# A change to a kernel

A Trainium2 kernel in raw Bass. Each change is traced through the code before it is run; then its result is given, and at the end why.

## The inputs

From the reference program:

~~~python
D_MODEL = 1024
BATCH = 1
SEQ = 256
DEPTH = 2
GRID_W = 64
CTX_LEN = 256
N_MIXERS = 4
Q_BLOCK = 128
ROPE_BASE = 10000.0
EPS = 1e-6
ADA_CHUNKS = 6
RET_HEADS = 4
RET_DK = D_MODEL // RET_HEADS
RET_DV = 2 * RET_DK
RET_CHUNK = 128
DIFF_HEADS = 8
DIFF_DH = D_MODEL // (2 * DIFF_HEADS)
DIFF_DV = 2 * DIFF_DH
NA_HEADS = 16
NA_DH = D_MODEL // NA_HEADS
NA_WIN_H = 8
NA_WIN_W = 16
MLA_HEADS = 16
MLA_Q_RANK = 256
MLA_KV_RANK = 128
MLA_NOPE = 64
MLA_ROPE = 32
MLA_V = 64
MLA_QK = MLA_NOPE + MLA_ROPE
FFN_HIDDEN = -(-8 * D_MODEL // (3 * 256)) * 256
CHUNK = 64
D_FF = 4096
LN_EPS = 1e-5
NORM_EPS = 1e-6
H_A = 4
DK_A = 128
DV_A = 128
CONV_K = 4
A_QK = H_A * DK_A
A_V = H_A * DV_A
H_B = 4
D_B = 128
B_PREV = 8
REL_CLIP = 128
B_W = H_B * D_B
H_C = 8
HKV_C = 2
G_C = H_C // HKV_C
D_C = 64
WINDOW = 128
C_PREV = WINDOW // CHUNK
C_Q = H_C * D_C
C_KV = HKV_C * D_C
N_BRANCH = 3
IN_SPLITS = (A_QK, A_QK, A_V, H_A, H_A, A_V, B_W, B_W, B_W, C_Q, C_KV, C_KV)
D_IN = sum(IN_SPLITS)
def setup_inputs(seed=0):
    out = dict(first_inputs(seed))
    for name, value in second_inputs(seed + 1).items():
        if name != "x":
            out[name + "_2"] = value
    return out
def setup_inputs(seed=0):
    import zlib
    import numpy as np
    out = dict(_drawn_inputs(seed))
    spreads = {}
    factors = {'ret_norm_g': 8.0,
     'diff_q_norm_g': 8.0,
     'diff_k_norm_g': 8.0,
     'diff_lambda': 8.0,
     'diff_subln_g': 25.116,
     'b_in_2': 8.0,
     'a_log_2': 4.779,
     'gdn_norm_g_2': 44.279,
     'rel_bias_2': 29.55,
     'sinks_2': 30.62,
     'b_gate_2': 8.0}
    for name, (base, spread) in spreads.items():
        noise = np.random.default_rng([zlib.crc32(name.encode()), seed]).standard_normal(out[name].shape)
        drawn = base * np.exp(spread * noise) if base else spread * noise
        out[name] = jnp.asarray(drawn.astype(out[name].dtype))
    for name, factor in factors.items():
        out[name] = (out[name] * factor).astype(out[name].dtype)
    return out
~~~

## The kernel

This version passes the check below. Parts that the changes do not touch are left out, as marked.

~~~python
import math
from contextlib import ExitStack
import numpy as np
import concourse.bass as bass
from concourse import mybir
F32 = mybir.dt.float32
F32R = mybir.dt.float32r
ALU = mybir.AluOpType
ACT = mybir.ActivationFunctionType
AX = mybir.AxisListType.X
P = 128
D = 1024
DC = D // P
T = 256
TT = 2 * T
CTX, LAT = slice(0, T), slice(T, TT)
# ... lines 17 to 19 left out
FFN_B = 22
FF_B = 32
# ... lines 22 to 25 left out
RAW, SPLIT = 4, 2
# ... lines 27 to 42 left out
    for name, tiles, groups in phases:
# ... lines 44 to 55 left out
def build(nc, ws, xt, col1, row1, col2, row2, relb, cst, ret_cst, ret_dist, c64, crow, aw, out):
    KB = 1024
    base = -(-nc.sbuf_base // 64) * 64
    def at(name, shape, kb, dtype=F32):
        return nc.alloc_sbuf_tensor_at(name, shape, dtype, offset=base + int(kb * KB) // 32 * 32)
    raw = at("raw", [P, RAW, 16, P], 0)
    w_lo = at("w_lo", [P, RAW, 16, P], 0, F32R)
    w_hi = at("w_hi", [P, SPLIT, 16, P], 32, F32R)
    X = at("X", [P, DC, TT], 48)
    h_hi = at("h_hi", [P, DC, TT], 64, F32R)
# ... lines 66 to 71 stand in the diff
    bandC = at("bandC", [P, 2, T], 93)
    cs = at("cs", [P, 6, P], 96)
    ident, ones, ones64, rot_ret, rot_diff, swap64 = (cs[:, i, :] for i in range(6))
# ... lines 75 to 83 left out
    small = at("small", [P, 16], 103.4)
# ... lines 85 to 87 left out
    AR = 106
# ... lines 89 to 95 left out
    V = at("V", [P, RET_H, 4, TT], AR + 32)
# ... lines 97 to 101 left out
    att = at("att", [P, 2, 6, T], AR + 84)
    nrm = at("nrm", [P, 2, TT], AR + 96)
    y_hi = at("y_hi", [P, 16, TT], AR + 32, F32R)
    y_lo = at("y_lo", [P, 16, TT], AR, F32R)
    gs = at("gs", [P, 2, TT], AR + 84)
# ... lines 107 to 112 stand in the diff
    unused = at("unused", [P, D], 99, mybir.dt.bfloat16)
    QK1 = at("QK1", [P, 12, TT], AR)
    V1 = at("V1", [P, 4, D], AR + 24)
# ... lines 116 to 121 left out
    dtmp = at("dtmp", [P, 2, 2, T], AR + 76)
    SO1 = at("SO1", [P, 2, T], AR + 80)
    RO1 = at("RO1", [P, 2, T], AR + 82)
    d_hi = at("d_hi", [P, DC, T], AR + 84, F32R)
    d_lo = at("d_lo", [P, DC, T], AR + 92, F32R)
# ... lines 127 to 134 stand in the diff
    CV = at("CV", [P, 12, T], AR + 48)
    za = at("za", [P, 4, T], AR + 60)
    QKVp = at("QKVp", [P, 12, T + 3], AR + 64)
# ... lines 138 to 178 left out
    with ExitStack() as ctx:
        ps = ctx.enter_context(nc.psum_tensor("ps", [P, 8, 512], F32))
        def sem(name):
            return ctx.enter_context(nc.semaphore(name))
        raw_full = [sem(f"raw_full{s}") for s in range(RAW)]
        (hi_done, lo_done, tile_used, sums_taken, mod_ready, tables_in, params_in, layer_used,
         x_in, silu_c_ready, operand_ready, silu_ready) = map(sem, (
            "hi_done", "lo_done", "tile_used", "sums_taken", "mod_ready", "tables_in", "params_in",
            "layer_used", "x_in", "silu_c_ready", "operand_ready", "silu_ready"))
        (mean_ready, sq_ready, square_sum, std_ready, scaled, normed, lgam_exp, lgam_one,
         lgam_ln, decays_exp, decays_ready, lgam_ready) = map(sem, (
            "mean_ready", "sq_ready", "square_sum", "std_ready", "scaled", "normed",
            "lgam_exp", "lgam_one", "lgam_ln", "decays_exp", "decays_ready", "lgam_ready"))
        (rot_ready, rot_taken, att_ready, att_decayed, ho_ready, ho_var, ho_std, ho_normed, ho_turned, ho_copied,
         ada_taken) = map(sem, (
            "rot_ready", "rot_taken", "att_ready", "att_decayed", "ho_ready", "ho_var", "ho_std", "ho_normed",
            "ho_turned", "ho_copied", "ada_taken"))
        (lam_dot, lam_exp, qk_ready, qk_sq, qk_sums, qk_sums_taken, qk_std, drot_ready, drot_taken,
         s_ready, s_max, s_exp, s_prob, s_turned, s_copied, so_ready, so_taken, so_sq, so_sum, so_var,
         so_std) = map(sem, (
            "lam_dot", "lam_exp", "qk_ready", "qk_sq", "qk_sums", "qk_sums_taken", "qk_std", "drot_ready", "drot_taken", "s_ready", "s_max", "s_exp", "s_prob", "s_turned", "s_copied", "so_ready",
            "so_taken", "so_sq", "so_sum", "so_var", "so_std"))
        (kswap_ready, kswap_taken, conv_silu, n_sq, n_sum, n_var, n_std,
         b_s, b_max, b_exp, b_prob, b_turned, b_copied, b_o, b_taken, bias_ready) = map(sem, (
# ... lines 203 to 205 left out
        (g_mid, g_lin, g_exp, g_ln, g_rate, gd_ready, gd_sums, gd_taken, gd_exp, gd_turned,
         gd_diff, gd_decay, gd_kk, inv_ready, inv_p, inv_pc, inv_done, inv_next, uw_ready,
         uw_taken, sc_w, sc_v, sc_s, sc_next, go_sq, go_sum, go_var, go_std, out_done) = map(sem, (
# ... lines 209 to 212 left out
        waits_passed, ada_turned, cond_ready, cols_in, tables_ready, consts_in = map(sem, ("waits_passed", "ada_turned", "cond_ready", "cols_in", "tables_ready", "consts_in"))
        go_copied, block_ready = map(sem, ("go_copied", "block_ready"))
        (kc_in, za_in, conv_qk, conv_v, ba_in, ba_twice, gates_ready, k_taken, v_turned, v_taken) = map(sem, (
            "kc_in", "za_in", "conv_qk", "conv_v", "ba_in", "ba_twice", "gates_ready", "k_taken", "v_turned",
            "v_taken"))
        uu_ready = sem("uu_ready")
        half_done = sem("half_done")
        part_done, x_ready, hi_half, ln_var, first_hi, sq_added, x_added = map(sem, (
# ... lines 221 to 226 stand in the diff
            "logit_in", "dist_in", "lam_in", "band_in", "mod_scaled", "lgam_abs", "za_ready",
            "centred"))
        block = ctx.enter_context(nc.Block())
        def tiles(phase, layer, eng, body, first=0, count=None, per=4):
            n0, _, total = PH[phase]
            count = total - first if count is None else count
            turns = count // per
            done = 0
            if turns > 1:
                with eng.Fori(0, turns) as i:
                    for u in range(per):
                        body(i, u, n0 + first + u, i * (per // 4) + layer * (NL // 4))
                done = turns * per
            for u in range(done, count):
                body(0, u, n0 + first + u, layer * (NL // 4))
# ... lines 242 to 244 left out
        FFN_IN_ADA = [2, 1] * 11
        FFN_OUT_ADA = [2, 2, 2, 2, 2, 2, 2, 1, 0, 0, 0]
# ... lines 247 to 253 left out
        def group(phase, layer, g):
            return layer * GL + g + PH[phase][1]
        def raw_slot(s):
            return s % RAW
        def pair(phase, g):
            return 2 * ((PH[phase][1] + g) % 2)
# ... lines 260 to 262 left out
        def bank(phase, g):
            g += PH[phase][1]
            return 2 * (g % 2) + g // 2 % 2
        @block.sync
        def _(sp):
# ... lines 268 to 277 left out
            sp.dma_start(out, X[:, :, LAT]).then_inc(out_done, 16)
            sp.wait_ge(out_done, 16)
        @block.gpsimd
        def _(pool):
# ... lines 282 to 293 left out
            pool.wait_ge(sums_taken, group("ffn_out0", 0, 2) + 2)
# ... lines 295 to 297 left out
            pool.wait_ge(sums_taken, group("ffn_out1", 0, 2) + 2)
# ... lines 299 to 317 left out
        def _(pe):
            mm = nc.tensor.matmul
            def pass_wait():
                pe.sem_inc(waits_passed)
            def product(out_, blk, s, rhs_hi, rhs_lo, start, stop):
# ... lines 323 to 328 stand in the diff
                return mm(out_, x_lo, w_hi[:, s % SPLIT, blk], start=False, stop=stop)
            def wait_tile(s, turn):
                pe.wait_ge(lo_done, turn * 4 + s + 1)
            def wide(phase, layer, rhs_hi, rhs_lo, width, first=0, count=None, ring=False, blocks=None, early=None):
                if width == T and not ring:
                    pe.wait_ge(sums_taken, group(phase, layer, first + 2))
                    pass_wait()
                def body(i, u, s, turn):
                    wait_tile(s, turn)
                    ahead = 1 if width == TT else -1
                    pe.wait_ge(sums_taken, group(phase, layer, i * 4 + first + u + ahead))
                    b = pair(phase, first + u) if width == TT else bank(phase, first + u)
                    o = [ps[:, b + mi, 0:TT] if width == TT else ps[:, b, mi * T:(mi + 1) * T] for mi in range(2)]
                    if blocks is not None and first + u == 0:
                        for c in range(DC):
                            pe.wait_ge(block_ready, blocks + c + 1)
                            pass_wait()
                            for mi in range(2):
                                ins = product(o[mi], mi * DC + c, s, rhs_hi[:, c, :], rhs_lo[:, c, :],
                                              c == 0 and (mi == 0 or width == TT),
                                              c == DC - 1 and (mi == 1 or width == TT))
                    else:
                        for mi in range(2):
                            if mi and early is not None:
                                early(first + u)
                            for c in range(DC):
                                ins = product(o[mi], mi * DC + c, s, rhs_hi[:, c, :], rhs_lo[:, c, :], c == 0, c == DC - 1)
                    ins.then_inc(tile_used, 1)
                tiles(phase, layer, pe, body, first, count, per=4 if early is None else 16)
            def values(phase, layer, x_hi, x_lo, nblk, first, count, after=None):
                def body(i, u, s, turn):
                    wait_tile(s, turn)
                    pe.wait_ge(sums_taken, group(phase, layer, i * 4 + first + u + (1 if nblk == 4 else -1)))
                    b = pair(phase, first + u) if nblk == 4 else bank(phase, first + u)
                    for kb in range(nblk):
                        o = ps[:, b + kb // 2, (kb % 2) * T:(kb % 2 + 1) * T].rearrange("p (a b) -> p a b", b=P)
                        for c in range(DC):
                            tok = slice(kb * P, kb * P + P)
                            ins = product_rows(o, slice(c, 16, DC), s, x_hi[:, c, tok], x_lo[:, c, tok],
                                               c == 0, c == DC - 1)
                    ins.then_inc(tile_used, 1)
                    if after is not None:
                        after(u)
                tiles(phase, layer, pe, body, first, count, per=4 if after is None else 16)
            def deep(phase, layer, rhs_hi, rhs_lo, width, parts, complete, early=None):
                def body(i, u, s, turn):
                    wait_tile(s, turn)
                    q = u % parts
                    if q == 0:
                        pe.wait_ge(sums_taken, group(phase, layer, u // parts + 1))
# ... lines 379 to 412 stand in the diff
                tiles(phase, 0, pe, body(0), 0, 1)
                tiles(phase, 0, pe, body(1), 1, 8)
                tiles(phase, 0, pe, body(9), 9, 1)
                tiles(phase, 0, pe, last, 10, 1)
            def squares(q, cols, some, sq, bank_=5):
                width = cols.stop - cols.start
                for c in some:
                    pe.wait_ge(sq_ready, q * DC + c + 1)
                    pass_wait()
# ... lines 422 to 424 left out
            def added_squares(q, width, sq, number):
                pe.wait_ge(sq_added, number)
                pass_wait()
# ... lines 428 to 434 left out
            def centre(q):
                pe.wait_ge(x_added, q - 3)
                pass_wait()
                block_sums(lambda c: SQ_LAT[:, c, :], (6, 7)).then_inc(mean_ready, 1)
            def layer_norm(q, phase, layer, start=True):
                added_squares(q, T, SQ_LAT, q - 1)
                pe.wait_ge(sums_taken, group(phase, layer, 4) + 2)
                pass_wait()
# ... lines 443 to 458 left out
            def ada_rows_raw(t, bank_):
                pe.wait_ge(raw_full[raw_slot(t)], 16 * (t // RAW + 1))
# ... lines 461 to 485 left out
            pe.wait_ge(operand_ready, 1)
# ... lines 487 to 497 left out
            def ret_scores(h, part):
                if part == 0 and h:
                    pe.wait_ge(att_decayed, h)
                for kb in range(3 * part, 3 * part + 3):
                    own, cols = (kb, LAT) if kb < 4 else (kb - 4, CTX)
# ... lines 503 to 700 left out
            head_sums(3)
            pe.wait_ge(operand_ready, 6)
# ... lines 703 to 720 stand in the diff
                layer_norm(layer * 3 + 4, "ff1_out", layer)
                wide("w_in", layer, l_hi, l_lo, T, 0, 4, blocks=layer * 3 * DC + 5 * DC)
                have(2)
                wide("w_in", layer, l_hi, l_lo, T, 4, 8, ring=True)
                values("w_in", layer, l_hi, l_lo, 2, 12, 2)
                wide("w_in", layer, l_hi, l_lo, T, 14, 2, ring=True)
                def key_value(i, u, s, turn):
                    wait_tile(s, turn)
                    pe.wait_ge(sums_taken, group("w_in", layer, 15))
# ... lines 730 to 739 left out
                def rates(i, u, s, turn):
                    wait_tile(s, turn)
                    pe.wait_ge(sums_taken, group("w_in", layer, 16))
# ... lines 743 to 750 left out
                pass_wait()
# ... lines 752 to 755 left out
                def weights():
                    turn = layer * (NL // 4)
                    for k in range(12):
                        s = PH["w_gate"][0] + k
                        b = low_bank("w_gate", k)
                        for j in range(2 * DC):
                            if j == 0:
                                wait_tile(s, turn)
                                pe.wait_ge(sums_taken, group("w_gate", layer, k + (1 if k else 2)))
# ... lines 765 to 770 left out
                    for u in range(4):
                        s = PH["w_br"][0] + u
                        br = u // 2 + 1
                        for j in range(16):
                            if j == 0:
                                wait_tile(s, turn)
                            if j % 8 == 0:
                                pe.wait_ge(sums_taken, group("w_br", layer, 2 * u + j // 8 + 1))
# ... lines 779 to 792 left out
                pass_wait()
                mm(ps[:, 2, 0:T], swap64, kc[:, 0, :], start=True, stop=True).then_inc(kswap_ready, 1)
                pe.wait_ge(ba_in, layer + 1)
                pass_wait()
# ... lines 797 to 880 left out
                for lv in range(6):
# ... lines 882 to 901 left out
                    if lv == 3:
                        pe.wait_ge(k_taken, layer + 1)
                        pass_wait()
# ... lines 905 to 908 left out
                pass_wait()
# ... lines 910 to 920 left out
                for n in range(4):
                    if n:
                        pe.wait_ge(sc_next, layer * 3 + n)
                        pass_wait()
# ... lines 925 to 930 left out
                    pass_wait()
# ... lines 932 to 936 left out
                    if n == 0:
                        pe.wait_ge(uw_taken, layer + 1)
                        pass_wait()
# ... lines 940 to 953 left out
                pass_wait()
# ... lines 955 to 958 left out
                def branch(i, u, s, turn):
                    wait_tile(s, turn)
                    for half in range(2):
                        g = 2 * (u + 4) + half
                        pe.wait_ge(sums_taken, group("w_br", layer, g + 1))
# ... lines 964 to 970 left out
                tiles("w_br", layer, pe, branch, 4, 2)
                have(4)
                def mixer_sums(u):
                    if u == 2:
                        centre(layer * 3 + 5)
                    elif u == 3:
                        pe.wait_ge(sums_taken, group("w_out", layer, 3) + 2)
                        pass_wait()
# ... lines 979 to 987 stand in the diff
        def _(act):
            fn = nc.scalar.activation
            def split_hi(s, turn):
                act.wait_ge(raw_full[raw_slot(s)], turn * 16 + 16 * (s // 4 + 1))
                act.wait_ge(tile_used, turn * 4 + s + 1)
                nc.scalar.copy(w_hi[:, s % SPLIT], raw[:, raw_slot(s)]).then_inc(hi_done, 1)
            def only_split(phase, layer, first=0, count=None, per=4):
                tiles(phase, layer, act, lambda i, u, s, turn: split_hi(s + SPLIT, turn), first, count, per)
# ... lines 996 to 1001 left out
            def next_hi(q, s, turn, half):
                if half == 0:
                    act.wait_ge(raw_full[raw_slot(s)], turn * 16 + 16 * (s // 4 + 1))
# ... lines 1005 to 1007 left out
            def squares(q, cols, some, sq):
                for c in some:
                    fn(sq[:, c, 0:cols.stop - cols.start], X[:, c, cols], ACT.Square).then_inc(sq_ready, 1)
            def scales(q, cols, gains, hi, sq=None):
                for c in range(DC):
# ... lines 1013 to 1017 left out
                    nc.scalar.copy(hi[:, c, :], v).then_inc(normed, 1)
            def rms_root(q, width, bank_=5):
# ... lines 1020 to 1022 left out
                fn(rr[:, 0:width], rr[:, 0:width], ACT.Exp, scale=-0.5).then_inc(std_ready, 1)
            def layer_norm(q, phase, layer, gains):
                s, turn = PH[phase][0] + PH[phase][2] - 1 + SPLIT, layer * (NL // 4)
                next_hi(q, s, turn, 0)
                act.wait_ge(sums_taken, group(phase, layer, 4) + 2)
# ... lines 1028 to 1034 left out
            def ada_gains(layer, which, parts):
                def of(c):
                    return [(part, (mod[:, layer, 8 * (which + 1) + c, j:j + 1], mod[:, layer, 8 * which + c, j:j + 1]))
                            for part, j in parts]
# ... lines 1039 to 1042 left out
                    return [(slice(0, T), (cols2[:, g + c:g + c + 1], cols2[:, b + c:b + c + 1]))]
                return of
            def swiglu(phase, layer, dst, width, number):
# ... lines 1046 to 1058 stand in the diff
            fn(silu_c[:], cols1[:, C_COND:C_COND + 16].rearrange("p (a b) -> p a b", b=2), ACT.Silu
               ).then_inc(silu_c_ready, 1)
            def ada_hi(t, used, count):
                act.wait_ge(raw_full[raw_slot(t)], 16 * (t // RAW + 1))
                if used:
                    act.wait_ge(tile_used, used + SPLIT)
                nc.scalar.copy(w_hi[:, t % SPLIT], raw[:, raw_slot(t)]).then_inc(hi_done, count)
# ... lines 1066 to 1081 left out
            for c in range(DC):
# ... lines 1083 to 1087 left out
                else:
                    act.drain()
                    nc.scalar.copy(h_hi[:, c, :], SQ[:, c, :]).then_inc(normed, 2)
# ... lines 1091 to 1093 left out
            def next_aT(many):
                for _ in range(many):
                    n = next(aT_count)
                    if n >= 2:
                        act.wait_ge(aT_used, n - 1)
                    act.dma_start(aT[:, n % 2], aw[n]).then_inc(aT_full[n % 2], 16)
            act.wait_ge(c_rows_in, 16)
            fn(c_rows[:], c_rows[:], ACT.Silu).then_inc(c_rows_ready, 1)
# ... lines 1102 to 1104 left out
            fn(small[:, 0:8], small[:, 0:8], ACT.Exp).then_inc(lgam_exp, 1)
            act.wait_ge(lgam_one, 1)
            fn(small[:, 8:16], rr[:, 0:8], ACT.Ln).then_inc(lgam_ln, 1)
# ... lines 1108 to 1147 left out
            def split_ada(phase, plan):
                def body(i, u, s, turn):
                    split_hi(s + SPLIT, turn)
                    next_aT(plan[u + 1])
# ... lines 1152 to 1252 left out
            act.wait_ge(sums_taken, group("diff_out", 0, 3) + 2)
            squares(3, LAT, range(6), SQ_LAT)
            last = PH["diff_out"][0] + 3 + SPLIT
            next_hi(3, last, 0, 0)
            act.wait_ge(sums_taken, group("diff_out", 0, 4) + 2)
            squares(3, LAT, range(6, DC), SQ_LAT)
            next_hi(3, last, 0, 1)
# ... lines 1260 to 1273 stand in the diff
                    only_split(phase, layer, 0, 13)
                    act.wait_ge(centred, q - 3)
                    squares(q, LAT, range(6), SQ_LAT)
# ... lines 1277 to 1280 left out
                def in_split(i, u, s, turn):
                    if u == 15:
                        n = s + SPLIT
                        act.wait_ge(raw_full[raw_slot(n)], turn * 16 + 16 * (n // 4 + 1))
                        act.wait_ge(tile_used, turn * 4 + n + 1)
                        nc.scalar.copy(w_hi[:, n % SPLIT, 0:DC, 0:8], raw[:, raw_slot(n), 0:DC, 0:8]).then_inc(hi_done, 1)
                    else:
                        split_hi(s + SPLIT, turn)
                    if u == 9:
                        act.wait_ge(za_in, layer + 1)
                        fn(za[:], za[:], ACT.Silu).then_inc(za_ready, 1)
# ... lines 1292 to 1296 left out
                    elif u == 16:
                        act.wait_ge(conv_v, layer + 1)
                        fn(CV[:, 8:12], CV[:, 8:12], ACT.Silu).then_inc(conv_silu, 1)
# ... lines 1300 to 1304 left out
                def gate_out(k, function):
# ... lines 1306 to 1308 left out
                    act.wait_ge(sums_taken, group("w_gate", layer, k + 2))
                    for mi in range(2):
                        blk = (2 * k + 8 + mi) % 24
# ... lines 1312 to 1374 left out
                squares(layer * 3 + 5, LAT, range(4), SQ_LAT)
                only_split("w_out", layer, 2, 1)
# ... lines 1377 to 1383 stand in the diff
        def _(dve):
            tt, ts, stt, copy = (nc.vector.tensor_tensor, nc.vector.tensor_scalar, nc.vector.scalar_tensor_tensor,
                                 nc.vector.tensor_copy)
            def split_lo(s, turn):
                dve.wait_ge(hi_done, turn * 4 + s + 1)
                tt(w_lo[:, raw_slot(s)], raw[:, raw_slot(s)], w_hi[:, s % SPLIT].bitcast(F32), ALU.subtract
                   ).then_inc(lo_done, 1)
# ... lines 1391 to 1411 left out
            def each(phase, layer, take, first=0, count=None, per=4, split_first=False, ada=None):
                def body(i, u, s, turn):
                    if split_first:
                        split_lo(s + SPLIT, turn)
                    dve.wait_ge(tile_used, turn * 4 + s + 1 + SPLIT)
                    take(i, u)
                    if not split_first:
                        split_lo(s + SPLIT, turn)
                    if ada is not None:
                        ada_halves(ada[u])
                tiles(phase, layer, dve, body, first, count, per if ada is None else 32)
            def halves(hi, lo, src):
                copy(hi, src)
                dve.drain()
                return tt(lo, src, hi.bitcast(F32), ALU.subtract)
# ... lines 1427 to 1436 left out
            def lo_part(q, c, lo, hi, v):
                dve.wait_ge(normed, q * DC + c + 1)
                tt(lo[:, c, :], v, hi[:, c, :].bitcast(F32), ALU.subtract).then_inc(block_ready, 1)
            def norm(q, cols, hi, lo, sq, then=None):
                width = cols.stop - cols.start
                dve.wait_ge(std_ready, q + 1)
                for c in range(DC + 2):
                    if c < DC:
                        tt(sq[:, c, 0:width], X[:, c, cols], rr[:, 0:width], ALU.mult).then_inc(scaled, 1)
# ... lines 1446 to 1448 left out
                copy(small[:, 15:16], small[:, 14:15]).then_inc(operand_ready, 1)
            def add_squares(q, width, sq):
# ... lines 1451 to 1455 left out
                tt(sq[:, 0, 0:width], sq[:, 0, 0:width], sq[:, 1, 0:width], ALU.add).then_inc(sq_added, 1)
# ... lines 1457 to 1469 left out
            def layer_norm(q, phase, layer):
# ... lines 1471 to 1479 left out
                stt(dev, ps[:, 5, 0:T], 1.0 / D, dev, ALU.mult, ALU.subtract).then_inc(ln_var, 1)
# ... lines 1481 to 1486 left out
                for c in range(DC + 2):
                    if c < DC:
                        if c:
                            dve.drain()
                        tt(X[:, c, LAT], X[:, c, LAT], dev, ALU.mult).then_inc(scaled, 1)
# ... lines 1492 to 1495 left out
                    if c == 5:
                        dve.wait_ge(hi_done, turn * 4 + s + 1)
                        tt(w_lo[:, raw_slot(s), 8:16], raw[:, raw_slot(s), 8:16],
                           w_hi[:, s % SPLIT, 8:16].bitcast(F32), ALU.subtract).then_inc(lo_done, 1)
                dve.drain()
                copy(small[:, 15:16], small[:, 14:15]).then_inc(operand_ready, 1)
            def swiglu(phase, layer, gates, prods, hi, lo, width, number, ada=None):
                def take(i, u):
                    b = pair(phase, u) if width == TT else bank(phase, u)
                    up = ps[:, b + 1, 0:TT] if width == TT else ps[:, b, T:TT]
                    dve.wait_ge(silu_ready, layer * 64 + i * 4 + u + number + 1)
                    tt(prods[:, u % 2, 0:width], gates[:, u % 2, 0:width], up, ALU.mult)
                    dve.drain()
                    blk = bass.ds(i * 4 + u, 1)
# ... lines 1510 to 1515 stand in the diff
            dve.sem_inc(layer_used, 1)
            nc.vector.memset(small[:], 0.0)
# ... lines 1518 to 1523 left out
            halves(cond4[:, :, 0:2], cond4[:, :, 2:4], silu_c[:]).then_inc(cond_ready, 1)
            dve.wait_ge(consts_in, 16)
            tt(parts_sum[:], ident[0:4, 0:2], ident[0:4, 2:4], ALU.add).then_inc(tables_ready, 1)
            def ada_copy(t, bank_):
                copy(ada_row[:, t % 2], ps[0:4, bank_, 0:T]).then_inc(ada_taken, 1)
# ... lines 1529 to 1539 left out
            def ada_lo(t, count):
                dve.wait_ge(hi_done, t + 1)
                tt(w_lo[:, raw_slot(t)], raw[:, raw_slot(t)], w_hi[:, t % SPLIT].bitcast(F32), ALU.subtract
                   ).then_inc(lo_done, count)
            def scaled_x(c):
                tt(SQ[:, c, :], X[:, c, :], root0[:], ALU.mult).then_inc(scaled, 1)
            def first_parts(c):
# ... lines 1547 to 1552 left out
                tt(h_lo[:, c, :], SQ[:, c, :], h_hi[:, c, :].bitcast(F32), ALU.subtract).then_inc(block_ready, 1)
# ... lines 1554 to 1585 left out
            copy(small[:, 15:16], small[:, 14:15]).then_inc(operand_ready, 1)
            dve.drain()
            dve.wait_ge(logit_in, 16)
            stt(small[:, 0:8], lgam[:], -1.0, lgam[:], ALU.mult, ALU.min).then_inc(lgam_abs, 1)
            dve.wait_ge(lgam_exp, 1)
            ts(rr[:, 0:8], small[:, 0:8], 1.0, None, ALU.add).then_inc(lgam_one, 1)
# ... lines 1592 to 1604 left out
            def take_v(i, u):
                b = pair("ret_qkv", u)
                dst = V[:, bass.ds(i * 2 + u // 2, 1), :, (u % 2) * T:(u % 2 + 1) * T]
# ... lines 1608 to 1645 left out
            def take_g(i, u):
                dve.wait_ge(silu_ready, i * 4 + u + 1)
                for mi in range(2):
                    blk = i * 8 + 2 * u + mi
# ... lines 1650 to 1654 left out
                halves(y_hi[:, two, :], y_lo[:, two, :], gp[:]).then_inc(sums_taken, 1)
            each("ret_g", 0, take_g, ada=RET_G_ADA)
            dve.drain()
            copy(small[:, 15:16], small[:, 14:15]).then_inc(operand_ready, 1)
            def add_gated(layer, which, m, sums, parts):
                for part, cols, j in parts:
                    ins = stt(X[:, m, cols], sums[:, part], mod[:, layer, 8 * which + m, j:j + 1], X[:, m, cols],
                              ALU.mult, ALU.add)
                return ins
            both = [(CTX, CTX, 0), (LAT, LAT, 1)]
# ... lines 1665 to 1678 left out
            norm(1, slice(0, TT), h_hi[:], h_lo[:], SQ_RET)
            swiglu("ffn_in0", 0, fs, fs, hid_hi, hid_lo, TT, 8, FFN_IN_ADA)
            def ffn_out(phase, layer, number, parts, ada=None):
                each(phase, 0, lambda i, u: None, 0, 10, ada=ada)
                for m in range(DC):
                    if m < DC - 1:
# ... lines 1685 to 1691 stand in the diff
                copy(small[:, 15:16], small[:, 14:15]).then_inc(sums_taken, 2)
            ffn_out("ffn_out0", 0, 0, both, FFN_OUT_ADA)
            last = PH["ffn_out0"][0] + 10 + SPLIT
            next_lo(2, last, 0)
            next_lo(2, last, 1)
            norm(2, slice(0, TT), h_hi[:], h_lo[:], SQ)
            def diff_lo(n):
                split_lo(PH["diff_in"][0] + n, 0)
# ... lines 1700 to 1731 left out
            def diff_prob(r):
# ... lines 1733 to 1741 left out
                stt(P1[:, r % 2], E1[:, r % 2, 1], sx[:, 7:8], P1[:, r % 2], ALU.mult, ALU.add).then_inc(s_prob, 1)
# ... lines 1743 to 1749 left out
            def head_scale(g):
# ... lines 1751 to 1755 left out
                if g == 3:
                    ins.then_inc(operand_ready, 1)
# ... lines 1758 to 1825 left out
            def take_diff_out(i, u):
                b = bank("diff_out", u)
                for mi in range(2):
                    ins = add_gated(1, 2, 2 * u + mi, ps[:, b, mi * T:mi * T + T], lat)
# ... lines 1830 to 1833 left out
            dve.wait_ge(tile_used, last + 1 + SPLIT)
            take_diff_out(0, 3)
# ... lines 1836 to 1842 stand in the diff
            ffn_out("ffn_out1", 1, 1, lat)
            for c in range(5, DC):
                first_lo(c)
            split_lo(PH["ffn_out1"][0] + 10 + SPLIT, 0)
            dve.drain()
            copy(small[:, 15:16], small[:, 14:15]).then_inc(operand_ready, 1)
            with dve.Fori(0, LAYERS2) as layer:
                def scale_residual():
                    ts(X[:, :, LAT], X[:, :, LAT], ALPHA, None, ALU.mult)
                    dve.drain()
                def scaled_sum(phase, width_pair, factor):
# ... lines 1854 to 1860 stand in the diff
                    def take(i, u):
                        if u % 4 == 3:
                            m = 2 * (u // 4)
                            add(slice(m, m + 2), pair(phase, u // 4))
# ... lines 1865 to 1867 left out
                        elif u == 12:
                            centre(layer * 3 + n, 6)
                        elif u == 14:
                            add_squares(layer * 3 + n, T, SQ_LAT)
                    each(phase, layer, take, 0, 15, per=16)
                    dve.wait_ge(tile_used, layer * NL + PH[phase][0] + 16 + SPLIT)
# ... lines 1874 to 1880 stand in the diff
                    for tap in (0, 1) if st % 2 == 0 else (2, 3):
                        for blk in (st - st % 2, st - st % 2 + 1):
                            w = cols2[:, C_CONV + tap * 12 + blk:C_CONV + tap * 12 + blk + 1]
                            x = QKVp[:, blk, tap:tap + T]
                            if tap == 0:
                                ins = ts(CV[:, blk, :], x, w, None, ALU.mult)
                            else:
                                ins = stt(CV[:, blk, :], x, w, CV[:, blk, :], ALU.mult, ALU.add)
# ... lines 1889 to 1894 left out
                def take_in(i, u):
# ... lines 1896 to 1925 left out
                    if u == 7:
                        dve.drain()
                        copy(small[:, 15:16], small[:, 14:15]).then_inc(za_in, 1)
                    elif u == 16:
                        dve.drain()
                        copy(small[:, 15:16], small[:, 14:15]).then_inc(kc_in, 1)
# ... lines 1932 to 1938 left out
                def in_tile(i, u, s, turn):
# ... lines 1940 to 1942 left out
                    elif u == 15:
                        dve.wait_ge(hi_done, turn * 4 + n + 1)
                        tt(w_lo[:, raw_slot(n), 0:DC, 0:8], raw[:, raw_slot(n), 0:DC, 0:8],
                           w_hi[:, n % SPLIT, 0:DC, 0:8].bitcast(F32), ALU.subtract).then_inc(lo_done, 1)
# ... lines 1947 to 1998 left out
                def soft_out(r):
                    dve.wait_ge(b_o, layer * 12 + r + 1)
                    if r < 4:
                        rows, blk = slice(0, P), 4 + r
                    else:
                        h = r - 4
                        rows, blk = slice(64 * (h % 2), 64 * (h % 2) + 64), 8 + h // 2
# ... lines 2006 to 2108 left out
                def branch_half(k):
                    br, m0 = (k // 4 + 1) % 3, 2 * (k % 4)
                    b = low_bank("w_br", k)
                    sums = ps[:, b, :].rearrange("p (a c) -> p a c", c=T)
# ... lines 2113 to 2199 left out
                halves(o_hi[:, 0:4, :], o_lo[:, 0:4, :], oA[:]).then_inc(operand_ready, 1)
# ... lines 2201 to 2203 left out
                def last_branch(i, u):
# ... lines 2205 to 2212 left out
                    if u == 1:
                        ins.then_inc(operand_ready, 1)
# ... lines 2215 to 2223 left out
                split_lo(PH["w_out"][0] + 1 + SPLIT, layer * (NL // 4))
# ... lines 2225 to 2227 left out
                split_lo(PH["w_out"][0] + 2 + SPLIT, layer * (NL // 4))
                add_squares(layer * 3 + 5, T, SQ_LAT)
                dve.wait_ge(tile_used, layer * NL + PH["w_out"][0] + 4 + SPLIT)
# ... lines 2231 to 2237 stand in the diff
def blocks1024(w):
    return w.reshape(8, P, -1, 2, P).transpose(2, 1, 3, 0, 4).reshape(-1, P, 16, P)
def pairs1024(a, b):
    both = np.stack([a.reshape(8, P, -1, P), b.reshape(8, P, -1, P)], 0)
    return both.transpose(3, 2, 0, 1, 4).reshape(-1, P, 16, P)
# ... lines 2243 to 2302 left out
def kernel(**inp):
# ... lines 2304 to 2310 left out
    parts = [ada[4:8], ada[0:4], ret, deep_blocks(ret_out)]
# ... lines 2312 to 2318 left out
    for l in range(LAYERS2):
        for k in ("1", "2"):
            if k == "2":
                w = a["w_in_2"][l]
                small = np.zeros((D, 2 * P), f32)
# ... lines 2324 to 2372 left out
~~~

## The check

Each version is built for the chip and then run in the instruction-level simulator with its race detector on. The run must end, and the outputs must be finite and agree with the reference within bounds. A version can fail by a data race, a semaphore race, a deadlock, NaN or inf, wrong values, a read of memory that it has not written, or a refusal by the build. The simulator fills memory that was never written with NaN and refuses most reads of bytes that still belong to an earlier tile.

## Change 1, to the kernel above

~~~diff
--- before.py
+++ after.py
@@ -66,6 +66,8 @@
     h_lo = at("h_lo", [P, DC, TT], 80, F32R)
     l_hi = at("l_hi", [P, DC, T], 64, F32R)
     l_lo = at("l_lo", [P, DC, T], 72, F32R)
+    l_both = at("l_both", [P, 2, DC, T], 64, F32R)
+    h_both = at("h_both", [P, 2, DC, TT], 64, F32R)
     relB = at("relB", [P, 4, 2, T], 80)
     rows2 = at("rows2", [P, NROW2], 88)
     bandB = at("bandB", [P, 2, T], 91)
@@ -107,6 +109,7 @@
     gp = at("gp", [P, 2, TT], AR + 88)
     hid_hi = at("hid_hi", [P, FFN_B, TT], AR, F32R)
     hid_lo = at("hid_lo", [P, FFN_B, TT], AR + 44, F32R)
+    hid_both = at("hid_both", [P, 2, FFN_B, TT], AR, F32R)
     fs = at("fs", [P, 2, TT], AR + 88)
     c_rows = at("c_rows", [P, 2, D], AR + 101)
     aT = at("aT", [P, 2, D], AR + 92)
@@ -127,8 +130,9 @@
     lamv = at("lamv", [P, 4, 64], AR + 100)
     fh_hi = at("fh_hi", [P, FF_B, T], AR, F32R)
     fh_lo = at("fh_lo", [P, FF_B, T], AR + 32, F32R)
-    gs2 = at("gs2", [P, 2, T], AR + 88)
-    gp2 = at("gp2", [P, 2, T], AR + 92)
+    fh_both = at("fh_both", [P, 2, FF_B, T], AR, F32R)
+    two_sums = at("two_sums", [P, 2, 2, T], AR + 88)
+    small_part = at("small_part", [P, 2, T], AR + 92)
     gate = at("gate", [P, 24, T], AR)
     o_hi = at("o_hi", [P, 12, T], AR + 24, F32R)
     o_lo = at("o_lo", [P, 12, T], AR + 36, F32R)
@@ -221,6 +225,7 @@
             "part_done", "x_ready", "hi_half", "ln_var", "first_hi", "sq_added", "x_added"))
         shifted = sem("shifted")
         unit_done = sem("unit_done")
+        hid_ready, part_ready = map(sem, ("hid_ready", "part_ready"))
         aT_full = [sem(f"aT_full{n}") for n in range(2)]
         aT_used, c_rows_in, c_rows_ready = map(sem, ("aT_used", "c_rows_in", "c_rows_ready"))
         (logit_in, dist_in, lam_in, band_in, mod_scaled, lgam_abs, za_ready, centred) = map(sem, (
@@ -323,6 +328,30 @@
                 mm(out_, w_hi[:, s % SPLIT, blk], rhs_hi, start=start, stop=False)
                 mm(out_, w_hi[:, s % SPLIT, blk], rhs_lo, start=False, stop=False)
                 return mm(out_, w_lo[:, raw_slot(s), blk], rhs_hi, start=False, stop=stop)
+            def product_both(bank_, blk, s, rhs_both, rhs_hi, start, stop):
+                mm(ps[:, bank_, :].rearrange("p (a b) -> p a b", b=T), w_hi[:, s % SPLIT, blk], rhs_both,
+                   start=start, stop=False)
+                return mm(ps[:, bank_, T:TT], w_lo[:, raw_slot(s), blk], rhs_hi, start=False, stop=stop)
+            def gated(phase, layer, both, first=0, count=None, blocks=None):
+                if first == 0:
+                    pe.wait_ge(sums_taken, group(phase, layer, 2))
+                    pass_wait()
+                def body(i, u, s, turn):
+                    wait_tile(s, turn)
+                    pe.wait_ge(sums_taken, group(phase, layer, i * 4 + first + u + 1))
+                    b = pair(phase, first + u)
+                    if blocks is not None and first + u == 0:
+                        for c in range(DC):
+                            pe.wait_ge(block_ready, blocks + c + 1)
+                            pass_wait()
+                            for mi in range(2):
+                                ins = product_both(b + mi, mi * DC + c, s, both(c), both(c)[:, 0], c == 0, c == DC - 1)
+                    else:
+                        for mi in range(2):
+                            for c in range(DC):
+                                ins = product_both(b + mi, mi * DC + c, s, both(c), both(c)[:, 0], c == 0, c == DC - 1)
+                    ins.then_inc(tile_used, 1)
+                tiles(phase, layer, pe, body, first, count)
             def product_rows(out_, blk, s, x_hi, x_lo, start, stop):
                 mm(out_, x_hi, w_hi[:, s % SPLIT, blk], start=start, stop=False)
                 mm(out_, x_hi, w_lo[:, raw_slot(s), blk], start=False, stop=False)
@@ -379,34 +408,44 @@
                     if u == parts - 1:
                         pe.wait_ge(operand_ready, complete)
                         pass_wait()
+                    elif width == T and u < parts:
+                        pe.wait_ge(hid_ready, layer * 64 + FFN_B + (32 if phase == "ff2_out" else 0) + 8 * u + 8)
+                        pass_wait()
                     b = pair(phase, u // parts)
                     for mi in range(2):
                         if mi and early is not None:
                             early(u)
                         for c in range(DC):
-                            ins = product(ps[:, b + mi, 0:width], mi * DC + c, s, rhs_hi[:, q * DC + c, :],
-                                          rhs_lo[:, q * DC + c, :], q == 0 and c == 0, q == parts - 1 and c == DC - 1)
+                            begin, end = q == 0 and c == 0, q == parts - 1 and c == DC - 1
+                            if width == T:
+                                ins = product_both(b + mi, mi * DC + c, s, fh_both[:, :, q * DC + c, :],
+                                                   rhs_hi[:, q * DC + c, :], begin, end)
+                            else:
+                                ins = product(ps[:, b + mi, 0:width], mi * DC + c, s, rhs_hi[:, q * DC + c, :],
+                                              rhs_lo[:, q * DC + c, :], begin, end)
                     ins.then_inc(tile_used, 1)
                 tiles(phase, layer, pe, body, per=4 * parts)
             def ffn_out(phase, cols, number, after=None):
                 width = cols.stop - cols.start
                 pe.wait_ge(sums_taken, group(phase, 0, 2))
+                def one(m, w, s, blk, start, stop):
+                    if width == T:
+                        return product_both(m, w, s, hid_both[:, :, blk, cols], hid_hi[:, blk, cols], start, stop)
+                    return product(ps[:, m, 0:width], w, s, hid_hi[:, blk, cols], hid_lo[:, blk, cols], start, stop)
                 def body(first):
                     def run(i, u, s, turn):
                         wait_tile(s, turn)
                         for ci in range(2):
                             blk = bass.ds(i * 8 + 2 * (u + first) + ci, 1)
                             for m in range(DC):
-                                ins = product(ps[:, m, 0:width], ci * DC + m, s, hid_hi[:, blk, cols], hid_lo[:, blk, cols],
-                                              first == 0 and ci == 0, False)
+                                ins = one(m, ci * DC + m, s, blk, first == 0 and ci == 0, False)
                         ins.then_inc(tile_used, 1)
                     return run
                 def last(i, u, s, turn):
                     wait_tile(s, turn)
                     for m in range(DC):
                         for ci in range(2):
-                            ins = product(ps[:, m, 0:width], ci * DC + m, s, hid_hi[:, 20 + ci, cols],
-                                          hid_lo[:, 20 + ci, cols], False, ci == 1)
+                            ins = one(m, ci * DC + m, s, 20 + ci, False, ci == 1)
                         ins.then_inc(part_done if m < DC - 1 else tile_used, 1)
                         if after is not None and m >= 3:
                             after(m - 3)
@@ -703,18 +742,18 @@
             wide("diff_out", 0, d_hi, d_lo, T)
             added_squares(3, T, SQ_LAT, 2)
             squares(3, LAT, range(6, DC), SQ_LAT)
-            wide("ffn_in1", 0, h_hi[:, :, LAT], h_lo[:, :, LAT], T, 0, 4, blocks=3 * DC)
+            gated("ffn_in1", 0, lambda c: h_both[:, :, c, LAT], 0, 4, 3 * DC)
             pe.wait_ge(operand_ready, 7)
-            wide("ffn_in1", 0, h_hi[:, :, LAT], h_lo[:, :, LAT], T, 4, ring=True)
+            gated("ffn_in1", 0, lambda c: h_both[:, :, c, LAT], 4)
             pe.wait_ge(operand_ready, 8)
             ffn_out("ffn_out1", slice(0, T), 1)
             with pe.Fori(0, LAYERS2) as layer:
                 def have(k):
                     pe.wait_ge(operand_ready, layer * 7 + 9 + k)
                     pass_wait()
-                wide("ff1_in", layer, l_hi, l_lo, T, 0, 4, blocks=layer * 3 * DC + 4 * DC)
+                gated("ff1_in", layer, lambda c: l_both[:, :, c, :], 0, 4, layer * 3 * DC + 4 * DC)
                 have(0)
-                wide("ff1_in", layer, l_hi, l_lo, T, 4, ring=True)
+                gated("ff1_in", layer, lambda c: l_both[:, :, c, :], 4)
                 def early_mean(n):
                     return lambda u: centre(layer * 3 + n) if u == 12 else None
                 deep("ff1_out", layer, fh_hi, fh_lo, T, 4, layer * 7 + 10, early_mean(4))
@@ -979,9 +1018,9 @@
                         block_sums(x_block, (4, 5), stop=False)
                 wide("w_out", layer, m_hi, m_lo, T, early=mixer_sums)
                 layer_norm(layer * 3 + 5, "w_out", layer, False)
-                wide("ff2_in", layer, l_hi, l_lo, T, 0, 4, blocks=layer * 3 * DC + 6 * DC)
+                gated("ff2_in", layer, lambda c: l_both[:, :, c, :], 0, 4, layer * 3 * DC + 6 * DC)
                 have(5)
-                wide("ff2_in", layer, l_hi, l_lo, T, 4, ring=True)
+                gated("ff2_in", layer, lambda c: l_both[:, :, c, :], 4)
                 deep("ff2_out", layer, fh_hi, fh_lo, T, 4, layer * 7 + 15, early_mean(6))
                 layer_norm(layer * 3 + 6, "ff2_out", layer)
         @block.scalar
@@ -1046,13 +1085,17 @@
                 def body(i, u, s, turn):
                     if width == T:
                         split_hi(s + SPLIT, turn)
-                    b = pair(phase, u) if width == TT else bank(phase, u)
+                        act.wait_ge(tile_used, turn * 4 + s + 1 + SPLIT)
+                        b = pair(phase, u)
+                        nc.scalar.copy(small_part[:], ps[:, b:b + 2, T:TT]).then_inc(part_ready, 1)
+                        act.wait_ge(sums_taken, group(phase, layer, i * 4 + u + 3))
+                        fn(two_sums[:, u % 2, 0], two_sums[:, u % 2, 0], ACT.Silu).then_inc(silu_ready, 1)
+                        return
                     act.wait_ge(tile_used, turn * 4 + s + 1 + SPLIT)
                     act.wait_ge(sums_taken, group(phase, layer, i * 4 + u + 1))
-                    fn(dst[:, u % 2, 0:width], ps[:, b, 0:width], ACT.Silu).then_inc(silu_ready, 1)
-                    if width == TT:
-                        split_hi(s + SPLIT, turn)
-                        next_aT((FFN_IN_ADA + FFN_OUT_ADA)[u + 1])
+                    fn(dst[:, u % 2, 0:width], ps[:, pair(phase, u), 0:width], ACT.Silu).then_inc(silu_ready, 1)
+                    split_hi(s + SPLIT, turn)
+                    next_aT((FFN_IN_ADA + FFN_OUT_ADA)[u + 1])
                 tiles(phase, layer, act, body, per=4 if width == T else 32)
             both = [(CTX, 0), (LAT, 1)]
             act.wait_ge(cols_in, 16)
@@ -1260,14 +1303,14 @@
             rms_root(3, T)
             act.wait_ge(mod_scaled, 4)
             scales(3, LAT, ada_gains(1, 3, [(slice(0, T), 1)]), h_hi[:, :, LAT], SQ_LAT)
-            swiglu("ffn_in1", 0, fs, T, 30)
+            swiglu("ffn_in1", 0, two_sums, T, 30)
             only_split("ffn_out1", 0, 0, 10)
             for c in range(DC):
                 act.wait_ge(x_ready, DC + c + 1)
                 nc.scalar.copy(l_hi[:, c, :], X[:, c, LAT]).then_inc(first_hi, 1)
             only_split("ffn_out1", 0, 10, 1)
             with act.Fori(0, LAYERS2) as layer:
-                swiglu("ff1_in", layer, gs2, T, 52)
+                swiglu("ff1_in", layer, two_sums, T, 52)
                 def ff_out(phase, n):
                     q = layer * 3 + n
                     logs_and_exps()
@@ -1377,7 +1420,7 @@
                 act.wait_ge(sums_taken, group("w_out", layer, 3) + 2)
                 squares(layer * 3 + 5, LAT, range(4, 6), SQ_LAT)
                 layer_norm(layer * 3 + 5, "w_out", layer, ln_gains(1))
-                swiglu("ff2_in", layer, gs2, T, 84)
+                swiglu("ff2_in", layer, two_sums, T, 84)
                 ff_out("ff2_out", 6)
                 layer_norm(layer * 3 + 6, "ff2_out", layer, ln_gains(2))
         @block.vector
@@ -1510,6 +1553,21 @@
                     halves(hi[:, blk, 0:width], lo[:, blk, 0:width], prods[:, u % 2:u % 2 + 1, 0:width]
                            ).then_inc(sums_taken, 1)
                 each(phase, layer, take, split_first=width == T, ada=ada)
+                dve.drain()
+                copy(small[:, 15:16], small[:, 14:15]).then_inc(operand_ready, 1)
+            def half_sums(phase, layer, hi, lo, number, begin):
+                def body(i, u, s, turn):
+                    split_lo(s + SPLIT, turn)
+                    dve.wait_ge(part_ready, layer * 64 + i * 4 + u + begin + 1)
+                    b = pair(phase, u)
+                    tt(two_sums[:, u % 2], ps[:, b:b + 2, 0:T], small_part[:], ALU.add).then_inc(sums_taken, 1)
+                    dve.wait_ge(silu_ready, layer * 64 + i * 4 + u + number + 1)
+                    g = two_sums[:, u % 2, 0:1]
+                    tt(g, g, two_sums[:, u % 2, 1:2], ALU.mult)
+                    dve.drain()
+                    blk = bass.ds(i * 4 + u, 1)
+                    halves(hi[:, blk, 0:T], lo[:, blk, 0:T], g).then_inc(hid_ready, 1)
+                tiles(phase, layer, dve, body)
                 dve.drain()
                 copy(small[:, 15:16], small[:, 14:15]).then_inc(operand_ready, 1)
             dve.sem_inc(sums_taken, 2)
@@ -1685,7 +1743,11 @@
                         dve.wait_ge(part_done, number * (DC - 1) + m + 1)
                     else:
                         dve.wait_ge(tile_used, PH[phase][0] + 11 + SPLIT)
-                    add_gated(layer, 5, m, ps[:, m, :], parts).then_inc(x_ready, 1)
+                    ins = add_gated(layer, 5, m, ps[:, m, :], parts)
+                    if number == 1:
+                        dve.drain()
+                        ins = add_gated(layer, 5, m, ps[:, m, T:TT], parts)
+                    ins.then_inc(x_ready, 1)
                     if number == 1 and 2 <= m < DC - 1:
                         first_lo(m - 2)
                 dve.drain()
@@ -1836,7 +1898,7 @@
             next_lo(3, last + SPLIT, 0)
             next_lo(3, last + SPLIT, 1)
             norm(3, LAT, h_hi[:, :, LAT], h_lo[:, :, LAT], SQ_LAT)
-            swiglu("ffn_in1", 0, fs, fs, hid_hi, hid_lo, T, 30)
+            half_sums("ffn_in1", 0, hid_hi, hid_lo, 30, 0)
             def first_lo(c):
                 dve.wait_ge(first_hi, c + 1)
                 tt(l_lo[:, c, :], X[:, c, LAT], l_hi[:, c, :].bitcast(F32), ALU.subtract).then_inc(block_ready, 1)
@@ -1854,7 +1916,11 @@
                     def take(m, b):
                         x = X[:, m, LAT]
                         sums = (ps[:, b:b + 2, 0:T] if width_pair else ps[:, b, :].rearrange("p (a c) -> p a c", c=T))
-                        stt(x, sums, factor, x, ALU.mult, ALU.add).then_inc(sums_taken, 1)
+                        ins = stt(x, sums, factor, x, ALU.mult, ALU.add)
+                        if width_pair:
+                            dve.drain()
+                            ins = stt(x, ps[:, b:b + 2, T:TT], factor, x, ALU.mult, ALU.add)
+                        ins.then_inc(sums_taken, 1)
                     return take
                 def ff_out(phase, n):
                     add = scaled_sum(phase, True, 0.5)
@@ -1874,7 +1940,7 @@
                     take(0, 15)
                     layer_norm(layer * 3 + n, phase, layer)
                 scale_residual()
-                swiglu("ff1_in", layer, gs2, gp2, fh_hi, fh_lo, T, 52)
+                half_sums("ff1_in", layer, fh_hi, fh_lo, 52, 22)
                 ff_out("ff1_out", 4)
                 scale_residual()
                 def conv_step(st):
@@ -2231,7 +2297,7 @@
                 take_mix(0, 3)
                 layer_norm(layer * 3 + 5, "w_out", layer)
                 scale_residual()
-                swiglu("ff2_in", layer, gs2, gp2, fh_hi, fh_lo, T, 84)
+                half_sums("ff2_in", layer, fh_hi, fh_lo, 84, 54)
                 ff_out("ff2_out", 6)
                 dve.drain()
                 copy(small[:, 15:16], small[:, 14:15]).then_inc(layer_used, 1)
~~~

### Trace

**Step 1. The diff in order.**
- Aliases `l_both` (64), `h_both` (64), `hid_both` (AR) and `fh_both` (AR).
- `gs2`/`gp2` become `two_sums` (AR+88) and `small_part` (AR+92).
- New semaphores `hid_ready` and `part_ready`.
- PE: `product_both` and `gated`; `deep` and `ffn_out` use `product_both` at width T. The six `wide` calls of ffn_in1, ff1_in and ff2_in become `gated`.
- ACT `swiglu` at width T: copies `ps[:, b:b+2, T:TT]` to `small_part`, then applies Silu in place on `two_sums`.
- DVE: new `half_sums`; `ffn_out` for number 1 and `scaled_sum` add both bank halves, with a drain between.

**Step 2. Aliases.** `l_hi` takes 8×256×4 = 8 KiB at 64 and `l_lo` sits at 72. `h_hi` takes 16 KiB at 64 and `h_lo` sits at 80. `hid_hi` takes 22×512×4 = 44 KiB and `hid_lo` sits at AR+44. `fh_hi` takes 32 KiB and `fh_lo` sits at AR+32. Each alias therefore has index 0 on hi and index 1 on lo, and all are F32R. The bytes are written under the old names. Whether the builder insists on a writer under the alias's own name is not shown; it stays a residual risk.

**Step 3. Scratch placement.** `two_sums` is 2×2×256×4 = 4 KiB, AR+88 to AR+92, just after `hid_both` ends at AR+88. `small_part` is 2 KiB, AR+92 to AR+94. Can ffn_in1 now hit `aT` (AR+92 to AR+100) or `d_lo` (the same range)? `d_lo` already reuses `aT`'s bytes for diff_out. ACT writes `small_part` only after `act.wait_ge(tile_used, turn * 4 + s + 1 + SPLIT)` for ffn_in1's first tile. The PE finishes that tile after diff_out's matmuls, which were the readers of `d_hi` and `d_lo`. In the layer loop AR+90 to AR+92 is newly used. Some tenants there are in left-out lines. Printed tenants such as `QKVp` (12×259×4 = 12432 bytes from AR+64) end below AR+77.

**Step 4. The arithmetic in PSUM.** `product_both` sends w_hi·[hi, lo] into the two halves of one 512-column bank, then adds w_lo·hi to T:TT. The full product is the first half plus the second. Does `start` clear another open group? The Trainium skill's PSUM page states that `first_mm` clears bits over the whole 2 KiB bank. Here mi 0 and mi 1 have separate banks `b` and `b + 1`, and the c == 0 matmul writes both halves. The first half never gets `stop=True`; the same page says `last_mm` has no observable effect on hardware. An output of 512 fp32 exactly fills one bank. The moving operand `both(c)` is [P, 2, 256]. In `one`, with a `bass.ds` block, it is [P, 2, 1, 256], partition plus three dimensions, with 512 elements, which matches the output.

**Step 5. PE waits in `gated`.** `sums_taken` starts at 2. Tile g waits for base+g+1, which means g−1 groups of this phase are taken, so group g−2 is out of the same pair. At g = 0 the opening wait of base+2 means every earlier group is taken. For ffn_in1 the second call has 18 tiles: four Fori trips of four, then u = 16, 17, giving g = 20, 21. The parity `first + u` holds because i·4 is even. `block_ready` and the `have` waits remain.

**Step 6. The ACT and DVE handshake.** At g = 0, ACT runs `split_hi(s+2)`, waits for the tile, copies to `small_part`, and makes part_ready 1. DVE has done `split_lo(s+2)`, waits part_ready ≥ 1, adds, and increments sums_taken to base+3. ACT waits base+0+3, then runs Silu and increments silu_ready. DVE waits number+1, multiplies, drains, splits and increments `hid_ready`.

May ACT overwrite the single `small_part` at g = 1? Its copy follows its wait for base+3, posted by the DVE instruction that read it. May DVE overwrite `two_sums[:, 0]` at g = 2? ACT's Silu was awaited through `silu_ready`. DVE's product and `copy` are each followed by a drain. The last `tt` of `halves` reads that slot, but the next DVE add writes the other slot. The writer two trips later follows part_ready, and its neighbouring drains come after that reader.

ACT and DVE never read one bank together: DVE waits for ACT's copy, and the PE refills the pair only after DVE's add. No cycle appears, since DVE's `split_lo(s+2)` needs only ACT's earlier `split_hi(s+2)`.

**Step 7. Counts.** silu_ready offsets are 8+22 = 30, 30+22 = 52, 52+32 = 84, plus 64 per layer. part_ready starts at 0, 22, 54, also 64 per layer. The last tile of ff2_in in a layer, i = 7 and u = 3, waits layer·64+86, which is 54+32. `operand_ready` gains one per phase, as before.

**Step 8. Does the early `sums_taken` let a reader see unwritten hidden blocks?** Previously it followed `halves`. In `deep`, u = 0, 1, 2 read blocks 0–7, 8–15 and 16–23. They wait hid_ready ≥ base+8, +16, +24 with base layer·64+22 (or +54). u = 3 waits `operand_ready`, issued after the final drain. ffn_out1 waits `operand_ready` 8. Each reader is covered.

**Step 9. `deep` and `ffn_out` sums.** `deep` runs 16 tiles unrolled, since one turn of 16 is not above 1, so u // 4 gives groups 0–3 in banks 0–3. Its `early` `centre` uses bank 4. ffn_out1 uses banks 0–7 whole, after waiting for all earlier groups. DVE adds `ps[:, m, :]` through `sums[:, part]`, drains, then adds `ps[:, m, T:TT]`. The two stt instructions touch the same X block, and the drain sits between them; `x_ready` comes on the second. `scaled_sum` does likewise with factor 0.5 on both halves, and `sums_taken` comes on the second. w_out has `width_pair` False with `wide` unchanged. `lat` is in left-out lines; its use requires a T-wide part.

**Step 10. Operand rules.** DVE's add takes one PSUM and one SBUF tensor. The in-place product takes two SBUF tensors from partition 0. ACT reads two banks in one instruction, and the skill's errata page says trn2 allows reading multiple PSUM banks with a single instruction.

**Step 11. Weighing.** No printed line fails. The riskiest new access is the single `small_part`, closed by `act.wait_ge(sums_taken, group(phase, layer, i * 4 + u + 3))`. Next come hidden blocks read early, closed by the `hid_ready` wait. What remains is a builder objection to the aliases or an unseen tenant at AR+90. The forecast is that the version will pass.

Verdict before the run: it passes the check (chance of passing: 80 in 100).

### Result

The version read memory that it had not written, or went out of bounds.

~~~text
RuntimeError: Attempt to read data for sbuf tensor h_both_58 (id: 15) accessed memory that's potentially conflicting with
  - h_hi_53 (line 60, 
~~~

## Trying a fix

Step 2 left this as its residual risk: `h_both_58` (id 15) reads bytes written under `h_hi_53`; the message is cut after "line 60". `l_both`, `hid_both` and `fh_both` repeat it. Each pair needs one allocation, with both halves written and read through it.

~~~diff
--- before.py
+++ after.py
@@ -63,10 +63,8 @@
     w_hi = at("w_hi", [P, SPLIT, 16, P], 32, F32R)
     X = at("X", [P, DC, TT], 48)
-    h_hi = at("h_hi", [P, DC, TT], 64, F32R)
-    h_lo = at("h_lo", [P, DC, TT], 80, F32R)
-    l_hi = at("l_hi", [P, DC, T], 64, F32R)
-    l_lo = at("l_lo", [P, DC, T], 72, F32R)
     l_both = at("l_both", [P, 2, DC, T], 64, F32R)
     h_both = at("h_both", [P, 2, DC, TT], 64, F32R)
+    h_hi, h_lo = (h_both[:, n] for n in range(2))
+    l_hi, l_lo = (l_both[:, n] for n in range(2))
     relB = at("relB", [P, 4, 2, T], 80)
     rows2 = at("rows2", [P, NROW2], 88)
@@ -108,7 +106,6 @@
     gs = at("gs", [P, 2, TT], AR + 84)
     gp = at("gp", [P, 2, TT], AR + 88)
-    hid_hi = at("hid_hi", [P, FFN_B, TT], AR, F32R)
-    hid_lo = at("hid_lo", [P, FFN_B, TT], AR + 44, F32R)
     hid_both = at("hid_both", [P, 2, FFN_B, TT], AR, F32R)
+    hid_hi, hid_lo = (hid_both[:, n] for n in range(2))
     fs = at("fs", [P, 2, TT], AR + 88)
     c_rows = at("c_rows", [P, 2, D], AR + 101)
@@ -129,7 +126,6 @@
     d_lo = at("d_lo", [P, DC, T], AR + 92, F32R)
     lamv = at("lamv", [P, 4, 64], AR + 100)
-    fh_hi = at("fh_hi", [P, FF_B, T], AR, F32R)
-    fh_lo = at("fh_lo", [P, FF_B, T], AR + 32, F32R)
     fh_both = at("fh_both", [P, 2, FF_B, T], AR, F32R)
+    fh_hi, fh_lo = (fh_both[:, n] for n in range(2))
     two_sums = at("two_sums", [P, 2, 2, T], AR + 88)
     small_part = at("small_part", [P, 2, T], AR + 92)
~~~

Every hi and lo access becomes a view of the one tensor that the matmul reads, at the same addresses as before, so writer and reader share a name for all four pairs. New risks are an index that a view of a view does not accept, above all the dynamic `bass.ds` block, a left-out line that needs the tensor itself, and a later race or tenant at AR+90 that the first read hid. Passing is more likely than not. Chance of passing: 74 in 100.

The patched version passed the check.

The run confirms that the four pairs pass as views of one allocation each, dynamic block slices included; the message names only the `h_both` pair, and the run does not show whether the other three needed it, since none was tested alone. The patched version was not run on a chip. By the printed lines, the instructions, addresses and order stay the same, so the patch only quiets the check by giving it the true ownership. It gives up no overlap and no part of the change.

## Why change 1 failed

The check states the deciding rule: the simulator "refuses most reads of bytes that still belong to an earlier tile". Before the change, the `wide` calls of ffn_in1 read through the names that `scales` and `norm` had written, so those reads crossed no allocation. Bytes do not move, and the `block_ready` waits already order the reads behind the writes. By the code only the checker objects: addresses, dtype and order are right for a chip.

The trace in hindsight. Step 2 saw the point and put it to the wrong judge. It noted "The bytes are written under the old names", then asked only "Whether the builder insists on a writer under the alias's own name". The printed rule belongs to the simulator.

Asking who writes `h_both` by that name would have settled it: the printed calls of `scales` and `norm` get `h_hi` and `h_lo`, and the first printed access through `h_both` is PE's read in `gated`. An overlay that the kernel already had, `l_hi` over `h_hi`, is written under its own name before it is read, by `nc.scalar.copy(l_hi[:, c, :], X[:, c, LAT])`; the four new aliases have no such printed writer.

Step 11 then ranked `small_part` as the riskiest access and left the aliases among the remainders. Its sentence "No printed line fails" is false: the read of `h_both` in `gated` fails. The counts in steps 5, 7 and 8 hold on recounting, and the patched version leaves that handshake unchanged.

To carry over. When a change adds a second fixed-address allocation over live bytes to read two buffers as one, check under which handle those bytes were last written; make the parts slices of one tensor, or write them through the handle that reads them, since this simulator refuses most reads of bytes that still belong to another allocation even at equal addresses.
